# A change to a kernel

A Trainium2 kernel in Tile. Each change is traced through the code before it is run; then its result is given, and at the end why.

## The inputs

From the reference program:

~~~python
D_MODEL = 2048
BATCH = 1
SEQ = 256
DEPTH = 1
BRANCH_WIDTH = 1024
N_BRANCH = 3
A_HEADS = 8
A_KV_HEADS = 2
A_HEAD_DIM = 128
A_WIDTH = A_HEADS * A_HEAD_DIM
IDX_HEADS = 16
IDX_DIM = 64
TOPK_MAX = 256
IDX_SCALE = (IDX_DIM ** -0.5) * (IDX_HEADS ** -0.5)
A_SCALE = A_HEAD_DIM ** -0.5
B_HEADS = 8
B_Q_RANK = 512
B_KV_RANK = 256
B_NOPE = 128
B_ROPE = 64
B_QK_DIM = B_NOPE + B_ROPE
B_V = 128
B_WIDTH = B_HEADS * B_V
B_SCALE = B_QK_DIM ** -0.5
ROPE_THETA = 10000.0
N_MEM = 256
C_HEADS = 4
C_HEAD_DIM = 256
C_WIDTH = C_HEADS * C_HEAD_DIM
C_SCALE = C_HEAD_DIM ** -0.5
REL_BUCKETS = 32
REL_MAX_DIST = 128
Q_BLOCK = 128
EPS = 1e-6
IN_SIZES = (
    A_WIDTH,
    A_KV_HEADS * A_HEAD_DIM,
    A_KV_HEADS * A_HEAD_DIM,
    A_WIDTH,
    IDX_HEADS * IDX_DIM,
    IDX_DIM,
    IDX_HEADS,
    B_Q_RANK,
    B_KV_RANK,
    B_ROPE,
    B_WIDTH,
    C_WIDTH,
    C_WIDTH,
    N_BRANCH * D_MODEL,
)
IN_WIDTH = int(sum(IN_SIZES))
D_HGRN = D_MODEL // 2
CHUNK = 64
def setup_inputs(seed=0):
    out = dict(first_inputs(seed))
    for name, value in second_inputs(seed + 1).items():
        if name != "x":
            out[name + "_2"] = value
    return out
def setup_inputs(seed=0):
    import zlib
    import numpy as np
    out = dict(_drawn_inputs(seed))
    spreads = {}
    factors = {'norm_g': 3.949,
     'mem_norm_g': 8.0,
     'a_q_norm_g': 8.0,
     'a_k_norm_g': 8.0,
     'b_q_lat_norm_g': 8.0,
     'b_kv_lat_norm_g': 8.0,
     'b_q_norm_g': 8.0,
     'b_k_norm_g': 8.0,
     'c_q_norm_g': 8.0,
     'c_k_norm_g': 8.0,
     'hgrn_norm_w_2': 200.0,
     'ffn_norm_w_2': 83.983,
     'final_norm_w_2': 23.709,
     'rel_bias': 2.855,
     'attn_norm_w_2': 8.0}
    for name, (base, spread) in spreads.items():
        noise = np.random.default_rng([zlib.crc32(name.encode()), seed]).standard_normal(out[name].shape)
        drawn = base * np.exp(spread * noise) if base else spread * noise
        out[name] = __import__('jax').numpy.asarray(drawn.astype(out[name].dtype))
    for name, factor in factors.items():
        out[name] = (out[name] * factor).astype(out[name].dtype)
    return out
~~~

## The kernel

This version passes the check below. Parts that the changes do not touch are left out, as marked.

~~~python
import math
from collections import deque
from contextlib import ExitStack
import numpy as np
import concourse.bass as bass
import concourse.tile as tile
from concourse import mybir
F32 = mybir.dt.float32
F32R = mybir.dt.float32r
I32 = mybir.dt.int32
AF = mybir.ActivationFunctionType
ALU = mybir.AluOpType
AX = mybir.AxisListType
P = 128
S = 256
D = 2048
EPS = 1e-6
NEG = 1e30
SENT = float(np.finfo(np.float32).min)
A_SCALE = 128 ** -0.5
B_SCALE = 192 ** -0.5
C_SCALE = 256 ** -0.5
IDX_SCALE = (64 ** -0.5) * (16 ** -0.5)
KG = 2
RAW = 5
LA = 3
NSLOT = 30
WARM = 3
def thresholds():
    return [0 if b == 0 else (b if b <= 16 else math.ceil(16 * 8 ** ((b - 16) / 16) - 1e-9))
            for b in range(32)]
def shape_constants():
    c = {}
    c["k_ident"] = np.eye(P, dtype=np.float32)
    t = np.arange(P)
    tri = np.where(t[None, :] <= t[:, None], 0.0, -1.0).astype(np.float32)
    c["k_causal"] = np.concatenate([tri, np.zeros((P, P), np.float32), tri], 1)
    lev = []
# ... lines 39 to 45 left out
    k5[:, 0] = np.tile(thr, 4)
    for b in range(4):
        k5[32 * b:32 * b + 32, 1 + b] = 1.0
    c["k_bucket"] = k5
    inv = np.float32(1) / np.power(np.float32(10000), np.arange(0, 64, 2, dtype=np.float32) / np.float32(64))
    c["k_freq"] = np.tile(inv.astype(np.float32)[None], (P, 1))
    return c
MARKS = []
NOTES = {}
def note(ins):
    import sys
    f = sys._getframe(2)
    NOTES[ins.ins.name if hasattr(ins, "ins") else ins.name] = f"{f.f_code.co_name}:{f.f_lineno}<{f.f_back.f_code.co_name}:{f.f_back.f_lineno}"
class Slots:
    def __init__(self, pool, n):
        self.pool, self.free, self.of, self.peak, self.n = pool, deque(range(n)), {}, 0, n
    def get(self, shape, dtype, name):
        assert self.free, f"no slot for {name}: " + " ".join(sorted(v[2] for v in self.of.values()))
        i = self.free.popleft()
        t = self.pool.tile([P, 1024], dtype, name=name, tag=f"u{i}")
        n = math.prod(shape[1:])
        assert n <= 1024
        v = t[:, :n]
        if len(shape) == 3:
            v = v.rearrange("p (a b) -> p a b", a=shape[1])
        elif len(shape) == 4:
            v = v.rearrange("p (a b c) -> p a b c", a=shape[1], b=shape[2])
        self.of[id(v)] = (v, i, name)
        self.peak = max(self.peak, self.n - len(self.free))
        return v
    def put(self, *vs):
        for v in vs:
            self.free.append(self.of.pop(id(v))[1])
class Job:
    def __init__(self, name, xk, w, n0, n, evac, ks=None, needs=None, xw=None):
        self.name, self.xk, self.w, self.n0, self.n, self.evac = name, xk, w, n0, n, evac
        self.ks = ks
        self.needs = needs or {}
        self.xw = xw
class Builder:
    def __init__(self, nc, tc, I, out, ctx):
        self.nc, self.tc, self.I, self.out = nc, tc, I, out
        pool = lambda name, bufs, **k: ctx.enter_context(tc.tile_pool(name=name, bufs=bufs, **k))
# ... lines 89 to 92 left out
        self.pw = pool("work", 2)
# ... lines 94 to 96 left out
        self.slots = Slots(pool("slots", 1), NSLOT)
# ... lines 98 to 103 left out
    def cols(ap):
        return math.prod(ap.shape[1:])
    def act(self, out, in_, func=AF.Copy, **k):
        self.debt["a"] += self.cols(out) * 1.04e-3 + 0.2
        self.nc.scalar.activation(out, in_, func, **k)
    def tt(self, out, a, b, op, eng="v"):
        self.debt[eng] += self.cols(out) * (1.04e-3 if eng == "v" else 2.3e-3) + 0.08
        (self.nc.vector if eng == "v" else self.nc.gpsimd).tensor_tensor(out, a, b, op=op)
    def ts(self, out, a, s1, s2=None, op0=ALU.mult, op1=None, eng="v"):
        self.debt[eng] += self.cols(out) * 1.04e-3 + 0.08
        k = {} if op1 is None else {"op1": op1}
        (self.nc.vector if eng == "v" else self.nc.gpsimd).tensor_scalar(out, a, s1, s2, op0=op0, **k)
    def stt(self, out, a, s, b, op0, op1):
        self.debt["v"] += self.cols(out) * 1.04e-3 + 0.08
        self.nc.vector.scalar_tensor_tensor(out, a, s, b, op0=op0, op1=op1)
    def red(self, out, in_, op=ALU.add, negate=None):
        self.debt["v"] += self.cols(in_) * 1.04e-3 + 0.08
        k = {} if negate is None else {"negate": negate}
        self.nc.vector.tensor_reduce(out, in_, axis=AX.X, op=op, **k)
    def copy(self, out, in_, eng="v"):
        if eng == "a":
            self.act(out, in_)
        else:
            self.debt["v"] += self.cols(out) * 1.04e-3 + 0.08
            self.nc.vector.tensor_copy(out, in_)
    def mm(self, out, lhsT, rhs, start=True, stop=True):
        self.debt["p"] += self.cols(rhs) * 1.67e-3
        ins = self.nc.tensor.matmul(out, lhsT, rhs, start=start, stop=stop)
        note(ins)
    def tr(self, out, in_):
        self.debt["p"] += 0.107
        k = in_.shape[0]
        ins = self.nc.tensor.transpose(out, in_, self.ident if k == P else self.ident[:k, :k])
        note(ins)
    def ps(self):
        return self.psp.tile([P, 512], F32, name="sp")
    def work(self, shape, name, dtype=F32, bufs=None):
        if bufs is None and math.prod(shape[1:]) == 512:
            t = self.pw.tile([P, 512], dtype, name=name, tag="t2", bufs=6)
            if len(shape) == 3:
                t = t.rearrange("p (a b) -> p a b", a=shape[1])
            elif len(shape) == 4:
                t = t.rearrange("p (a b c) -> p a b c", a=shape[1], b=shape[2])
            return t
        return self.pw.tile(shape, dtype, name=name, tag=name, **({} if bufs is None else {"bufs": bufs}))
    def const(self, shape, name, dtype=F32):
        return self.pc.tile(shape, dtype, name=name, tag=name)
    def rstd(self, out, ss, width):
        n = self.cols(ss)
        t = self.work([P, 16], "rs_t", bufs=4)[:, :n]
        self.ts(t, ss, 1.0 / width, EPS, ALU.mult, ALU.add)
        self.debt["g"] += 2.0
        self.nc.gpsimd.tensor_tensor(out, t, self.cneg[:, :n], op=ALU.pow)
    def add(self, gen, urgent=False):
        (self.urgent if urgent else self.lanes).append([gen, 0])
    def done(self, ev):
        self.events.add(ev)
    def wait(self, *evs):
        while not all(e in self.events for e in evs):
            yield 1
    def _advance(self, lane):
        if lane[1] > 0:
            lane[1] -= 1
        if lane[1] > 0:
            return True
        try:
            r = next(lane[0])
            lane[1] = r
            return True
        except StopIteration:
            return False
    def side(self, force=False):
        self.urgent = [l for l in self.urgent if self._advance(l)]
        for l in list(self.lanes):
            if not force and max(self.debt["a"], self.debt["v"]) > 1.6:
                break
            if not self._advance(l):
                self.lanes.remove(l)
        for e, s in (("a", 1.5), ("v", 1.4), ("g", 2.6), ("p", 9.0)):
            self.debt[e] = max(0.0, self.debt[e] - s)
    def force(self, ev):
        n = 0
        while ev not in self.events:
            self.side(True)
            n += 1
            assert n < 3000, f"{ev} never comes"
    def drive(self):
# ... lines 191 to 202 left out
        for i in range(n):
            while d < min(n, i + LA + RAW):
# ... lines 205 to 207 left out
                r = self.praw.tile([P, KG, 512], F32, name="raw")[:, :len(ks), :j.n]
# ... lines 209 to 211 left out
            while s < min(n, i + LA + 1):
                j, _, ks, _, _ = chunks[s]
                r = raws.pop(s)
                wh = self.ph.tile([P, KG, 512], F32R, name="wh")[:, :len(ks), :j.n]
                wl = self.pl.tile([P, KG, 512], F32R, name="wl")[:, :len(ks), :j.n]
# ... lines 217 to 223 left out
            if first:
                pts = [self.pacc.tile([P, 512], F32, name="acc")[:, :j.n] for _ in range(2)]
            wh, wl = whs.pop(i)
            for part in range(2):
                for kk, k in enumerate(ks):
                    hi, lo = j.xk(k)
                    for t in range(2):
# ... lines 231 to 236 left out
                        else:
                            nc.tensor.matmul(pts[t], a, wl[:, kk], start=False, stop=last and kk == len(ks) - 1)
            if last:
                j.evac(pts)
            self.side()
    def gen_T(self, src, hi, lo, g=None, ev=None, free=(), nk=4):
        banks = []
        for b in range(nk // 2):
            p = self.ps()
            for jj in range(2):
                for t in range(2):
                    self.tr(p[:, jj * 256 + t * P:jj * 256 + (t + 1) * P], src(t, 2 * b + jj))
            banks.append(p)
        yield 1
        for b, p in enumerate(banks):
            if g is None:
                h, l = hi[:, 2 * b:2 * b + 2, :].rearrange("p a b -> p (a b)"), lo[:, 2 * b:2 * b + 2, :].rearrange("p a b -> p (a b)")
                self.act(h, p)
                self.tt(l, p, h.bitcast(F32), ALU.subtract)
            else:
                for jj in range(2):
                    j = 2 * b + jj
                    self.act(hi[:, j, :], p[:, jj * 256:(jj + 1) * 256], AF.Copy, scale=g(j))
                for jj in range(2):
                    j = 2 * b + jj
                    self.stt(lo[:, j, :], p[:, jj * 256:(jj + 1) * 256], g(j), hi[:, j, :].bitcast(F32), ALU.mult, ALU.subtract)
        if free:
            self.slots.put(*free)
        if ev:
            self.done(ev)
    def evac_scaled(self, dst, rs):
        def f(pts):
            n = pts[0].shape[1]
            self.act(dst[:, 0, :n], pts[0], AF.Copy, scale=rs[:, 0:1])
            self.ts(dst[:, 1, :n], pts[1], rs[:, 1:2])
        return f
    def hilo(self, nk, name):
        hs = [self.slots.get([P, 4, 256], F32R, f"{name}h{i}") for i in range(nk // 4)]
        ls = [self.slots.get([P, 4, 256], F32R, f"{name}l{i}") for i in range(nk // 4)]
        return hs, ls
    @staticmethod
    def xk(hs, ls):
        return lambda k: (hs[k // 4][:, k % 4, :], ls[k // 4][:, k % 4, :])
    def head_ss(self, out, src, groups, width):
        sq = self.work([P, 1024], "sq", bufs=1)[:, :groups * width].rearrange("p (g w) -> p g w", g=groups)
        self.act(sq, src, AF.Square)
        self.red(out, sq)
    def attend(self, rounds):
        st = {}
        def s0(r):
            L = self.ps().rearrange("p (j s) -> p j s", j=2)
            r["logits"](L)
            r["L"] = L
        def s1(r):
            ns, L = r["ns"], r.pop("L")
            src = L[:, :, :ns]
            if r["add"] is not None:
                lg = self.work([P, 2, 256], "lg")[:, :, :ns]
                self.tt(lg, src, r["add"], ALU.add)
                src = lg
            nm = self.work([P, 2], "nm")
            sm = self.work([P, 2], "sm", bufs=4)
            self.red(nm, src, ALU.max, True)
            p = self.work([P, 2, 256], "prob")
            for j in range(2):
                self.act(p[:, j, :ns], src[:, j, :], AF.Exp, bias=nm[:, j:j + 1], accum_out=sm[:, j:j + 1])
            r["P"], r["sm"] = p, sm
        def s2(r):
            p, nst = r.pop("P"), r["ns"] // P
            pt = self.ps().rearrange("p (j b t) -> p j b t", j=2, b=2)
            for j in range(2):
                for b in range(nst):
                    self.tr(pt[:, j, b, :], p[:, j, b * P:(b + 1) * P])
            r["PT"] = pt
        def s3(r):
            pt, nst = r.pop("PT"), r["ns"] // P
            sb = self.work([P, 2, 2, P], "pT")
            self.act(sb[:, :, :nst, :], pt[:, :, :nst, :])
            r["PTs"] = sb
        def s4(r):
            sb, nst, dv = r.pop("PTs"), r["ns"] // P, r["dv"]
            o = self.ps()[:, :2 * dv].rearrange("p (j d) -> p j d", j=2)
            for j in range(2):
                for b in range(nst):
                    self.mm(o[:, j, :], sb[:, j, b, :], r["v"](j, b), start=b == 0, stop=b == nst - 1)
            r["O"] = o
        def s5(r):
            o, dv = r.pop("O"), r["dv"]
            rs = self.work([P, 2], "rsum")
            self.nc.vector.reciprocal(rs, r.pop("sm"))
            self.tt(r["out"], o, rs.unsqueeze(2).to_broadcast([P, 2, dv]), ALU.mult)
        stages = [s0, s1, s2, s3, s4, s5]
        for n in range(len(rounds) + len(stages) - 1):
            for i in reversed(range(len(stages))):
                if 0 <= n - i < len(rounds):
                    stages[i](rounds[n - i])
            yield 1
    def constants(self):
        nc, I = self.nc, self.I
        self.ident = self.const([P, P], "ident")
        nc.scalar.dma_start(self.ident, I["k_ident"])
        self.vr0 = self.slots.get([P, P], F32, "vr0")
        nc.scalar.dma_start(self.vr0[:16], I["mem_norm_g"][0].rearrange("(k p) -> k p", p=P))
        self.cneg = self.const([P, 16], "cneg")
        nc.vector.memset(self.cneg, -0.5)
        self.vT0 = self.const([P, 16], "vT0")
    def constants2(self):
        nc, I = self.nc, self.I
# ... lines 345 to 352 left out
        for n, r in rows:
            src = I[n][0]
            if n == "conv_w_2":
                src = src.rearrange("j (k p) -> (j k) p", p=P)
            else:
                src = src[:r * P].rearrange("(k p) -> k p", p=P)
            nc.gpsimd.dma_start(vr[o:o + r, :], src)
            self.vcol[n] = o
            o += r
# ... lines 362 to 367 left out
        gpe = self.const([P, 2, 64], "gpe")
        for i, n in enumerate(("b_q_norm_g", "b_k_norm_g")):
            nc.gpsimd.dma_start(gpe[:, i, :], I[n][0, 128:192].partition_broadcast(P))
        rel = self.const([P, 2, 8], "rel")
# ... lines 372 to 409 left out
        self.ts(kk, kk, magic, op0=ALU.add)
# ... lines 411 to 458 left out
        dl = self.const([P, 8], "dl")
        self.tt(dl, rel[:, 0, :], rel[:, 1, :], ALU.subtract)
        db = tmp[:, 0:224]
        self.nc.vector.memset(db, 0.0)
# ... lines 463 to 466 left out
        self.copy(self.dbh, db)
        self.tt(self.dbl, db, self.dbh.bitcast(F32), ALU.subtract)
        self.slots.put(tmp, tmi)
        self.done("bucket")
    def warm(self):
        z = self.work([P, 512], "warm")
        self.nc.vector.memset(z, 0.0)
        p = self.ps()
        for _ in range(WARM):
            self.nc.tensor.matmul(p[:, :256], z[:, :P], z[:, :256], start=True, stop=True)
        y = self.work([P, 512], "warm")
        self.act(y[:, :8], z[:, :8], AF.Square)
        p = self.ps()
        self.nc.tensor.transpose(p[:, :16], self.vr0[:16], self.ident[:16, :16])
        self.copy(self.vT0, p[:, :16])
        self.slots.put(self.vr0)
    def gen_in(self, src, name, g0, r, hs, ls, at, every):
        tiles = [self.slots.get([P, 2, 512], F32, f"{name}{c}") for c in range(4)]
        def load(c):
            self.nc.sync.dma_start(tiles[c], src[:, c * 512:(c + 1) * 512].rearrange("(b p) n -> p b n", p=P))
            self.done(f"{name}L{c}")
        if at < 0:
            load(0)
        for c in range(1 if at < 0 else 0, 4):
            self.pre.setdefault(max(at, 0) + every * c, []).append(lambda c=c: load(c))
        yield 0
        ss = self.const([P, 2, 4], f"ss_{name}")
        for c in range(4):
            t = tiles[c]
            yield from self.wait(f"{name}L{c}")
            yield from self.gen_T(lambda b, j: t[:, b, j * P:(j + 1) * P], hs[c], ls[c],
                                  g=lambda j: (self.vT0 if g0 is None else self.vT)[:, (g0 or 0) + 4 * c + j:(g0 or 0) + 4 * c + j + 1], ev=f"{name}T{c}")
            yield 1
            for b in range(2):
                sq = self.work([P, 1024], "sq", bufs=1)[:, :512]
                self.act(sq, t[:, b, :], AF.Square, accum_out=ss[:, b, c:c + 1])
            self.slots.put(t)
        s2 = self.const([P, 2], f"s2_{name}")
        self.red(s2, ss)
        self.rstd(r, s2, D)
        self.done(f"r_{name}")
    def gen_cT(self, blk, tag, g, dst, ev):
        ss = self.work([P, 2, 2], "ss4", bufs=4)
        for t in range(2):
            self.head_ss(ss[:, t, :], blk[:, t, :].rearrange("p (h w) -> p h w", h=2), 2, 256)
            yield 1
        rs = self.work([P, 2, 2], "rs4", bufs=4)
        self.rstd(rs.rearrange("p a b -> p (a b)"), ss.rearrange("p a b -> p (a b)"), 256)
        for t in range(2):
            v = blk[:, t, :].rearrange("p (h w) -> p h w", h=2)
            self.tt(v, v, rs[:, t, :].unsqueeze(2).to_broadcast([P, 2, 256]), ALU.mult, "g")
        yield 3
        banks = []
        for b in range(2):
            p = self.ps()
            for jj in range(2):
                for t in range(2):
                    self.tr(p[:, jj * 256 + t * P:jj * 256 + (t + 1) * P], blk[:, t, (2 * b + jj) * P:(2 * b + jj + 1) * P])
            banks.append(p)
        self.slots.put(blk)
        yield 1
        for b, p in enumerate(banks):
            self.act(dst[:, 2 * b, :], p[:, :256], AF.Copy, scale=g[:, 0:1])
            self.ts(dst[:, 2 * b + 1, :], p[:, 256:], g[:, 1:2])
        self.done(ev)
    def gen_C(self):
        sl = self.slots
# ... lines 534 to 543 left out
        rounds = []
        for b in range(2):
            for t in range(2):
                def logits(L, b=b, t=t):
                    for j in range(2):
                        for d in range(2):
                            self.mm(L[:, j, :], self.cqT[b][:, 2 * j + d, t * P:(t + 1) * P], self.ckT[b][:, 2 * j + d, :], start=d == 0, stop=d == 1)
# ... lines 551 to 556 left out
    def gen_bias(self):
        yield from self.wait("bucket")
        sl = self.slots
        self.bias = [sl.get([P, 8, P], F32, "bias0"), sl.get([P, 4, 256], F32, "bias1a"), sl.get([P, 4, 256], F32, "bias1b")]
        nc = self.nc
        dram = [self.pd.tile([8 * P, P * (i + 1)], F32, name=f"biasd{i}", tag=f"biasd{i}") for i in range(2)]
        def steps(G):
            ns = P * (G // 8 + 1)
            m = sl.get([P, 4, 256], F32R, "stepm")
            for j in range(4):
                g = 4 * G + j
                self.ts(m[:, j, :ns], self.posS[:, :ns], self.ptile[:, g:g + 1], None, ALU.is_le, eng="g")
            return m
# ... lines 570 to 596 left out
        sl = self.slots
# ... lines 598 to 628 left out
        for tt in (1, 0):
# ... lines 630 to 634 left out
            def s0(r):
                p = self.ps().rearrange("p (j s) -> p j s", j=nh)
                for i, h in enumerate(r["h"]):
                    hp, e = h // 2, h % 2
                    self.mm(p[:, i, :], iqT[hp // 4][64 * e:64 * e + 64, hp % 4, tt * P:(tt + 1) * P], ikT[64 * e:64 * e + 64, :ns])
                r["p"] = p
            def s1(r):
                z = self.work([P, 512], "relu")
                self.act(z, r.pop("p").rearrange("p j s -> p (j s)"), AF.Relu)
                r["z"] = z.rearrange("p (j s) -> p j s", j=nh)
            def s2(r):
                z = r.pop("z")
                for i, h in enumerate(r["h"]):
                    self.stt(acc, z[:, i, :], iw[:, tt, h:h + 1], cm if first[0] else acc, ALU.mult, ALU.add)
                    first[0] = False
# ... lines 650 to 657 left out
        for tt in (1, 0):
# ... lines 659 to 681 left out
        banks = []
# ... lines 683 to 696 left out
    def gen_A(self):
        sl = self.slots
# ... lines 699 to 703 left out
        for b in range(2):
# ... lines 705 to 707 left out
            sl.put(self.aq[b])
        yield from self.wait("bias")
        for i, x in enumerate(self.bias):
            ns = P if i == 0 else 256
            nh = 8 if i == 0 else 4
            for h in range(0, nh, 4):
                self.tt(x[:, h:h + 4, :], x[:, h:h + 4, :], self.am[min(i, 1)].unsqueeze(1).to_broadcast([P, 4, ns]), ALU.add, "g")
                yield 0
        self.o["a"] = [sl.get([P, 2, 512], F32, f"oa{b}") for b in range(2)]
        rounds = []
        for b in range(2):
            for t in range(2):
                for q in range(2):
                    def logits(L, b=b, t=t, q=q):
                        ns = P * (t + 1)
                        for j in range(2):
                            h = 2 * q + j
                            self.mm(L[:, j, :ns], qT[b][:, h, t * P:(t + 1) * P], kT[:, b, :ns])
                    rounds.append(dict(logits=logits, ns=P * (t + 1), dv=P,
                                       add=self.bias[0][:, 4 * b + 2 * q:4 * b + 2 * q + 2, :] if t == 0 else self.bias[1 + b][:, 2 * q:2 * q + 2, :],
                                       v=lambda j, st, b=b: self.akav[:, st, 256 + b * P:256 + (b + 1) * P],
                                       out=self.o["a"][b][:, t, 2 * q * P:(2 * q + 2) * P].rearrange("p (j d) -> p j d", j=2)))
        yield from self.attend(rounds)
        sl.put(*qT, kT, self.ctile, self.akav, *self.bias)
        self.done("o_a")
    def gen_lat(self):
        sl = self.slots
# ... lines 735 to 738 left out
        yield from self.gen_T(lambda t, j: mA[:, t, 80 + j * P:80 + (j + 1) * P] if j < 3 else mB[:, t, :P],
                              self.lqh, self.lql, g=lambda j: self.vT[:, gl + j:gl + j + 1], ev="latq")
        yield from self.gen_T(lambda t, j: mB[:, t, (1 + j) * P:(2 + j) * P], self.lkh, self.lkl,
                              g=lambda j: self.vT[:, gk + j:gk + j + 1], ev="latk", nk=2)
        sq = self.const([P, 2, 2], "sslat")
        skv = self.const([P, 2], "sskv")
        self.skpe = self.const([P, 2], "skpe")
        for t in range(2):
            def sqr(src, acc):
                w = self.work([P, 1024], "sq", bufs=1)[:, :src.shape[1]]
                self.act(w, src, AF.Square, accum_out=acc)
            sqr(mA[:, t, 80:464], sq[:, t, 0:1])
            sqr(mB[:, t, 0:128], sq[:, t, 1:2])
            sqr(mB[:, t, 128:384], skv[:, t:t + 1])
            sqr(mB[:, t, 384:448], self.skpe[:, t:t + 1])
        s1 = self.const([P, 2], "sq1")
        self.red(s1, sq)
        self.rstd(self.rq, s1, 512)
        self.rstd(self.rkv, skv, 256)
# ... lines 758 to 770 left out
    def gen_B(self):
        sl = self.slots
# ... lines 773 to 777 left out
        ct, sw = self.rope["q"]
        bc = lambda a, h: a.unsqueeze(2).to_broadcast([P, 2, h, a.shape[-1]])
        for b in range(4):
            yield from self.wait(f"uq{b}")
            x = self.uq[b].rearrange("p t (h w) -> p t h w", h=2)
            ss = self.work([P, 2, 4], "ss8", bufs=4)[:, 0, :]
            rs = self.work([P, 2, 4], "rs8", bufs=4)[:, 0, :]
            self.head_ss(ss, x.rearrange("p t h w -> p (t h) w"), 4, 192)
            self.rstd(rs, ss, 192)
# ... lines 787 to 837 left out
        rounds = []
        for b in range(4):
            for t in range(2):
                def logits(L, b=b, t=t):
                    ns = P * (t + 1)
                    for j in range(2):
                        h = 2 * (b % 2) + j
                        self.mm(L[:, j, :ns], qTn[b // 2][:, h, t * P:(t + 1) * P], kTn[b // 2][:, h, :ns], True, False)
                        self.mm(L[:, j, :ns], qTp[j][:, b, t * P:(t + 1) * P], kTp[:, b, :ns], False, True)
# ... lines 847 to 852 left out
    def block1(self):
        nc, I, sl = self.nc, self.I, self.slots
# ... lines 855 to 868 left out
        def start():
            yield from gmem
            yield from self.wait("vT")
            yield from gx
        self.add(start(), urgent=True)
# ... lines 874 to 876 left out
        jobs = self.jobs
        def block(store, ev, shape, rs, need=None):
            def evac(pts):
                if need:
                    self.force(need)
                t = sl.get(shape, F32, ev)
                store.append(t)
                self.evac_scaled(t, rs)(pts)
                self.done(ev)
            return evac
# ... lines 887 to 891 left out
                def e3(pts, e=e):
                    e(pts)
                    sl.put(*memh, *meml)
# ... lines 895 to 903 left out
        def e_mA(pts):
            self.mA = sl.get([P, 2, 464], F32, "mA")
            self.evac_scaled(self.mA, self.r1)(pts)
            self.done("ikw")
        def e_mB(pts):
            self.mB = sl.get([P, 2, 448], F32, "mB")
            self.evac_scaled(self.mB, self.r1)(pts)
            self.done("mB")
            self.lqh, self.lql = (sl.get([P, 4, 256], F32R, n) for n in ("lqh", "lql"))
            self.lkh, self.lkl = (sl.get([P, 2, 256], F32R, n) for n in ("lkh", "lkl"))
            self.add(self.gen_lat(), urgent=True)
        jobs.append(Job("mA", xk, w_in, 3584, 464, e_mA, k16))
        jobs.append(Job("mB", xk, w_in, 4048, 448, e_mB, k16))
        def e_ak(pts):
            self.akav = sl.get([P, 2, 512], F32, "akav")
            self.evac_scaled(self.akav, self.r1)(pts)
            self.done("akav")
# ... lines 921 to 934 left out
                def later():
                    yield 2
                    yield from self.gen_T(lambda t, j: o[:, t, j * P:(j + 1) * P], h, l, ev=f"u{n}{b}", free=(o,))
# ... lines 938 to 941 left out
        def g_evac(cb, n):
            def evac(pts):
                s = sl.get([P, 2, 512], F32, "sg")
                for t in range(2):
                    self.act(s[:, t, :], pts[t], AF.Sigmoid, scale=self.r1[:, t:t + 1])
                gate[cb, n] = s
                if cb == 3 and n == 2:
                    sl.put(*xh, *xl)
            return evac
        def y_evac(cb, n):
            def evac(pts):
# ... lines 953 to 959 left out
                    else:
                        y = self.work([P, 512], "yt")
                        self.tt(y, pts[t], s[:, t, :], ALU.mult)
                        self.tt(m[:, t, :], m[:, t, :], y, ALU.add, "g" if not (cb == 3 and n == 2) else "v")
                sl.put(s)
                if n == 2:
                    h, l = sl.get([P, 4, 256], F32R, f"mgh{cb}"), sl.get([P, 4, 256], F32R, f"mgl{cb}")
                    mT[cb] = (h, l)
                    def later():
                        yield 1
                        yield from self.gen_T(lambda t, j: m[:, t, j * P:(j + 1) * P], h, l, ev=f"mT{cb}", free=(m,))
                    self.add(later(), urgent=True)
                if cb == 3:
                    for b in range(2):
                        sl.put(*uT.pop(("cab"[n], b)))
            return evac
        mT = {}
        def latent_jobs():
            self.uq, self.kv = [], []
# ... lines 979 to 983 left out
                    def e4(pts, e=e):
                        e(pts)
                        sl.put(self.lqh, self.lql)
# ... lines 987 to 990 left out
            for b in range(4):
                e = block(self.kv, f"ukv{b}", [P, 2, 512], self.rkv, "lat")
                if b == 3:
                    def e5(pts, e=e):
                        e(pts)
                        sl.put(self.lkh, self.lkl)
# ... lines 997 to 999 left out
                jobs.append(Job(f"ukv{b}", lk, I["w_b_ukv"][0], b * 512, 512, e_, list(range(2)), {0: ["latk"]}))
        for i, nm in enumerate("cab"):
            n = "abc".index(nm)
            if nm == "a":
                latent_jobs()
            off = {"c": 6544, "a": 1536, "b": 4496}[nm]
            for b in range(2):
                jobs.append(Job(f"z{nm}{b}", xk, w_in, off + b * 512, 512, z_evac(nm, b), k16))
            for cb in range(4):
                jobs.append(Job(f"g{cb}{n}", xk, w_in, 7568 + n * 2048 + cb * 512, 512, g_evac(cb, i), k16))
                jobs.append(Job(f"y{cb}{n}", lambda k, nm=nm: (uT[nm, k // 4][0][:, k % 4, :], uT[nm, k // 4][1][:, k % 4, :]),
                                I["w_branch"][0, n], cb * 512, 512, y_evac(cb, i), list(range(8)),
                                {0: [f"u{nm}0"], 2: [f"u{nm}1"]} if cb == 0 else None))
        self.x1 = []
        self.h2 = []
# ... lines 1015 to 1017 left out
            def evac(pts):
                xr = sl.get([P, 2, 512], F32, "xres")
                nc.sync.dma_start(xr, I["x"][0][:, cb * 512:(cb + 1) * 512].rearrange("(b p) n -> p b n", p=P))
                x1 = sl.get([P, 2, 512], F32, f"x1{cb}")
                self.x1.append(x1)
                for t in range(2):
                    self.tt(x1[:, t, :], pts[t], xr[:, t, :], ALU.add)
                sl.put(xr)
                self.x_next(x1, cb, ssp, self.r2, self.h2, lambda j: self.vT[:, 16 + 4 * cb + j:17 + 4 * cb + j], "h2")
                if cb == 3:
                    for v in mT.values():
                        sl.put(*v)
            return evac
        for cb in range(4):
            jobs.append(Job(f"wo{cb}", lambda k: (mT[k // 4][0][:, k % 4, :], mT[k // 4][1][:, k % 4, :]), I["w_out"][0], cb * 512, 512, o_evac(cb),
                            k16, {2 * c: [f"mT{c}"] for c in range(4)} if cb == 0 else None))
    def x_next(self, x, cb, ssp, r, store, g, name):
        sl = self.slots
        h, l = sl.get([P, 4, 256], F32R, f"{name}h{cb}"), sl.get([P, 4, 256], F32R, f"{name}l{cb}")
        store.append((h, l))
        def later():
            yield 1
            yield from self.gen_T(lambda t, j: x[:, t, j * P:(j + 1) * P], h, l, g=g, ev=f"{name}{cb}")
            for t in range(2):
                sq = self.work([P, 1024], "sq", bufs=1)[:, :512]
                self.act(sq, x[:, t, :], AF.Square, accum_out=ssp[:, t, cb:cb + 1])
            if cb == 3:
                yield 1
                s2 = self.const([P, 2], f"s2{name}")
                self.red(s2, ssp)
                self.rstd(r, s2, D)
                self.done(f"r_{name}")
        self.add(later(), urgent=True)
    def gen_hgrn(self, hf):
        sl = self.slots
        arr = {}
        banks = []
        for nm in "fb":
            yield from self.wait(f"hz{nm}{hf}")
            yield 1
            z = self.hz[hf][nm]
            nf, nk = sl.get([P, 4, 256], F32, f"nf{nm}{hf}"), sl.get([P, 4, 256], F32, f"nk{nm}{hf}")
            arr[nm] = (nf, nk)
            for b in range(2):
                p = self.ps()
                for jj in range(2):
                    for t in range(2):
                        self.tr(p[:, jj * 256 + t * P:jj * 256 + (t + 1) * P], z[:, t, (2 * b + jj) * P:(2 * b + jj + 1) * P])
                yield 1
                mn, mx, e = self.work([P, 512], "hmn"), self.work([P, 512], "hmx"), self.work([P, 512], "he")
                self.ts(mn, p, 0.0, None, ALU.min)
                self.ts(mx, p, 0.0, None, ALU.max)
                self.tt(e, mn, mx, ALU.subtract, "g")
                self.act(e, e, AF.Exp)
                self.act(e, e, AF.Ln, bias=1.0)
                fl = lambda a: a[:, 2 * b:2 * b + 2, :].rearrange("p a b -> p (a b)")
                self.tt(fl(nf), e, mn, ALU.subtract, "g")
                self.tt(fl(nk), e, mx, ALU.add, "g")
            sl.put(z)
        yield from self.wait(f"hzq{hf}")
        yield 1
        z = self.hz[hf]["q"]
        q = sl.get([P, 4, 256], F32, f"q{hf}")
        for b in range(2):
            p = self.ps()
            for jj in range(2):
                for t in range(2):
                    self.tr(p[:, jj * 256 + t * P:jj * 256 + (t + 1) * P], z[:, t, (2 * b + jj) * P:(2 * b + jj + 1) * P])
            yield 1
            self.copy(q[:, 2 * b:2 * b + 2, :].rearrange("p a b -> p (a b)"), p, "a" if b else "v")
        sl.put(z)
        (PfX, RKf), (RbX, PKb) = arr["f"], arr["b"]
        Q, K = sl.get([P, 4, 256], F32, f"hQ{hf}"), sl.get([P, 4, 256], F32, f"hK{hf}")
        sc = sl.get([P, 2, 4, P], F32, f"hsc{hf}")
        if hf == 0:
            self.levels = sl.get([P, 7, P], I32, "levels")
            self.nc.gpsimd.dma_start(self.levels, self.I["k_levels"])
        flat = lambda a: a.rearrange("p h t -> p (h t)")
        self.act(flat(K), flat(RKf), AF.Exp, scale=-1.0)
        self.act(flat(Q), flat(PKb), AF.Exp, scale=-1.0)
        self.tt(flat(K), flat(K), flat(Q), ALU.add)
        yield 2
        def scores(q_):
            out = []
            for t in range(2):
                p = self.ps().rearrange("p (h t) -> p h t", h=4)
                for h in range(4):
                    self.mm(p[:, h, :], K[:, h, t * P:(t + 1) * P], q_[:, h, t * P:(t + 1) * P])
                out.append(p)
            return out
# ... lines 1108 to 1112 left out
        for li in range(8):
# ... lines 1114 to 1116 left out
            nb = 4 * 256 // (2 * m)
            self.act(vQ[:, :, 0, :], vRb[:, :, 0, :], AF.Exp, scale=-1.0)
            self.act(vQ[:, :, 1, :], vPf[:, :, 1, :], AF.Exp, scale=-1.0)
            self.tt(flat(Q), flat(Q), flat(q), ALU.mult)
            self.act(vK[:, :, 0, :], vRK[:, :, 0, :], AF.Exp, scale=-1.0)
            self.act(vK[:, :, 1, :], vPK[:, :, 1, :], AF.Exp, scale=-1.0)
            if li < 7:
                bc = lambda a: a.to_broadcast([P, nb, m])
# ... lines 1125 to 1175 left out
        sl = self.slots
# ... lines 1177 to 1180 left out
        banks = []
# ... lines 1182 to 1204 left out
        banks = []
# ... lines 1206 to 1221 left out
        nc, I, sl, jobs = self.nc, self.I, self.slots, self.jobs
# ... lines 1223 to 1227 left out
        self.hv, self.ho, self.cu, self.cb, self.mixT = {}, {}, {}, {}, {}
# ... lines 1229 to 1253 left out
        def u_evac(hf):
            def evac(pts):
                c = cc.pop(hf)
                for t in range(2):
                    self.stt(c[:, t, :], pts[t], self.r2[:, t:t + 1], c[:, t, :], ALU.mult, ALU.mult)
                self.cu[hf] = c
                self.done(f"cu{hf}")
                self.mixT[2 + hf] = (sl.get([P, 4, 256], F32R, f"mixh{2 + hf}"), sl.get([P, 4, 256], F32R, f"mixl{2 + hf}"))
                self.add(self.gen_conv(hf), urgent=True)
            return evac
# ... lines 1264 to 1274 left out
                def later():
                    yield 1
                    yield from self.gen_T(lambda t, j: o[:, t, j * P:(j + 1) * P], h, l, g=lambda j: self.vT[:, c + j:c + j + 1],
                                          ev=f"mix{hf}", free=(o,))
# ... lines 1279 to 1285 left out
        for hf in range(2):
            for kind, off in (("f", 1024), ("b", 2048), ("q", 0), ("v", 3072)):
                seq.append((f"p{kind}{hf}", off + hf * 512, p_evac(kind, hf)))
        for hf in range(2):
            seq += [(f"pc{hf}", 6144 + hf * 512, p_evac("c", hf)), (f"ph{hf}", 7168 + hf * 512, u_evac(hf)),
                    (f"pb{hf}", 5120 + hf * 512, p_evac("g", hf))]
        for hf in range(2):
# ... lines 1293 to 1299 left out
        def o_evac(cb):
            def evac(pts):
                x = self.x1[cb]
                for t in range(2):
                    self.tt(x[:, t, :], pts[t], x[:, t, :], ALU.add)
                c = self.vcol["ffn_norm_w_2"] + 4 * cb
                self.x_next(x, cb, ssp, self.r3, self.h3, lambda j: self.vT[:, c + j:c + j + 1], "h3")
                if cb == 3:
                    for v in mixT.values():
                        sl.put(*v)
            return evac
        ks = list(range(8, 16)) + list(range(8))
        for cb in range(4):
            jobs.append(Job(f"w2{cb}", lambda k: (mixT[k // 4][0][:, k % 4, :], mixT[k // 4][1][:, k % 4, :]), I["w_out_2"][0], cb * 512, 512, o_evac(cb),
                            ks, {0: ["mix2"], 2: ["mix3"], 4: ["mix0"], 6: ["mix1"]} if cb == 0 else None))
    def gen_hgrn_w(self, hf):
        if hf == 1:
            yield from self.wait("ho0")
        yield from self.gen_hgrn(hf)
    def ffn(self):
        nc, I, sl, jobs = self.nc, self.I, self.slots, self.jobs
# ... lines 1321 to 1327 left out
        def g_evac(j):
            def evac(pts):
                if j == 0:
                    self.force("r_h3")
                s = sl.get([P, 2, 512], F32, "sg")
                for t in range(2):
                    self.act(s[:, t, :], pts[t], AF.Silu, scale=self.r3[:, t:t + 1])
                sg[j] = s
            return evac
# ... lines 1337 to 1343 left out
                def later():
                    yield 1
                    yield from self.gen_T(lambda t, k: s[:, t, k * P:(k + 1) * P], h, l, ev=f"aT{j}", free=(s,))
# ... lines 1347 to 1351 left out
        def d_evac(half, cb):
            def evac(pts):
                x = self.x1[cb]
                if half == 1 and cb == 0:
                    for i in range(2):
                        g = sl.get([P, 1024], F32, f"gf{i}")
                        nc.gpsimd.dma_start(g, I["final_norm_w_2"][i * 1024:(i + 1) * 1024].partition_broadcast(P))
                        self.gf.append(g)
                for t in range(2):
                    self.tt(x[:, t, :], pts[t], x[:, t, :], ALU.add)
                    if half == 1:
                        sq = self.work([P, 1024], "sq", bufs=1)[:, :512]
                        self.act(sq, x[:, t, :], AF.Square, accum_out=self.ssf[:, t, cb:cb + 1])
                if half == 1 and cb < 3:
                    g = self.gf[cb // 2][:, (cb % 2) * 512:(cb % 2) * 512 + 512]
                    for t in range(2):
                        self.tt(x[:, t, :], x[:, t, :], g, ALU.mult, "g")
                if half == 0 and cb == 3:
                    for v in aT.values():
                        sl.put(*v)
                    aT.clear()
            return evac
        ak = lambda k: (aT[k // 4][0][:, k % 4, :], aT[k // 4][1][:, k % 4, :])
        for half, js in enumerate((range(6), range(6, 11))):
            for j in js:
                jobs.append(Job(f"fg{j}", xk, wg, j * 512, 512, g_evac(j), k16, {2 * c: [f"h3{c}"] for c in range(4)} if j == 0 else None))
                jobs.append(Job(f"fu{j}", xk, wg, 5632 + j * 512, 512, u_evac(j), k16))
            ks = list(range(4 * js[0], 4 * js[-1] + 4))
            for cb in range(4):
                jobs.append(Job(f"fd{half}{cb}", ak, wd, cb * 512, 512, d_evac(half, cb), ks,
                                {2 * i: [f"aT{j}"] for i, j in enumerate(js)} if cb == 0 else None))
    def finish(self):
        nc = self.nc
# ... lines 1385 to 1389 left out
        for cb in (3, 0, 1, 2):
            x = self.x1[cb]
            for t in range(2):
# ... lines 1393 to 1396 left out
                else:
                    self.ts(x[:, t, :], x[:, t, :], r[:, t:t + 1])
                (nc.sync if t else nc.scalar).dma_start(out[t * P:(t + 1) * P, cb * 512:(cb + 1) * 512], x[:, t, :])
def build(nc, tc, I, out):
# ... lines 1401 to 1412 left out
_INS = ["x", "mem", "positions", "rel_bias", "norm_g", "mem_norm_g", "w_in", "a_q_norm_g", "a_k_norm_g",
# ... lines 1414 to 1416 left out
_OUT = (1, 256, 2048)
def kernel(**inputs):
# ... lines 1419 to 1421 left out
    arrays, I = {}, {}
# ... lines 1423 to 1426 left out
    for key, a in arrays.items():
        ap = nc.dram_tensor(key, a.shape, mybir.dt.from_np(a.dtype), kind="ExternalInput").ap()
        name = key[3:-5]
        I[name] = ap
        if name.endswith("gate_up_2") or name.endswith("down_2"):
            I[name[:-2]] = ap
    out = nc.dram_tensor("out_0_dram", _OUT, F32, kind="ExternalOutput").ap()
# ... lines 1434 to 1438 left out
~~~

## The check

Each version is built for the chip and then run in the instruction-level simulator with its race detector on. The run must end, and the outputs must be finite and agree with the reference within bounds. A version can fail by a data race, a semaphore race, a deadlock, NaN or inf, wrong values, a read of memory that it has not written, or a refusal by the build. The simulator fills memory that was never written with NaN and refuses most reads of bytes that still belong to an earlier tile. Tile gives a tile its slot at its first write; tiles of one tag take their slots in the order in which the code first writes them, while other ready work may be reordered; a deadlock over slots is found when the kernel is built.

## Change 1, to the kernel above

~~~diff
--- before.py
+++ after.py
@@ -26,6 +26,7 @@
 LA = 3
 NSLOT = 30
 WARM = 3
+T2 = 5
 def thresholds():
     return [0 if b == 0 else (b if b <= 16 else math.ceil(16 * 8 ** ((b - 16) / 16) - 1e-9))
             for b in range(32)]
@@ -139,7 +140,7 @@
         return self.psp.tile([P, 512], F32, name="sp")
     def work(self, shape, name, dtype=F32, bufs=None):
         if bufs is None and math.prod(shape[1:]) == 512:
-            t = self.pw.tile([P, 512], dtype, name=name, tag="t2", bufs=6)
+            t = self.pw.tile([P, 512], dtype, name=name, tag="t2", bufs=T2)
             if len(shape) == 3:
                 t = t.rearrange("p (a b) -> p a b", a=shape[1])
             elif len(shape) == 4:
@@ -278,7 +279,7 @@
     def xk(hs, ls):
         return lambda k: (hs[k // 4][:, k % 4, :], ls[k // 4][:, k % 4, :])
     def head_ss(self, out, src, groups, width):
-        sq = self.work([P, 1024], "sq", bufs=1)[:, :groups * width].rearrange("p (g w) -> p g w", g=groups)
+        sq = self.work([P, 768], "sq", bufs=1)[:, :groups * width].rearrange("p (g w) -> p g w", g=groups)
         self.act(sq, src, AF.Square)
         self.red(out, sq)
     def attend(self, rounds):
@@ -297,7 +298,7 @@
             nm = self.work([P, 2], "nm")
             sm = self.work([P, 2], "sm", bufs=4)
             self.red(nm, src, ALU.max, True)
-            p = self.work([P, 2, 256], "prob")
+            p = self.work([P, 2, 256], "prob", bufs=3)
             for j in range(2):
                 self.act(p[:, j, :ns], src[:, j, :], AF.Exp, bias=nm[:, j:j + 1], accum_out=sm[:, j:j + 1])
             r["P"], r["sm"] = p, sm
@@ -326,10 +327,11 @@
             self.nc.vector.reciprocal(rs, r.pop("sm"))
             self.tt(r["out"], o, rs.unsqueeze(2).to_broadcast([P, 2, dv]), ALU.mult)
         stages = [s0, s1, s2, s3, s4, s5]
-        for n in range(len(rounds) + len(stages) - 1):
+        at = [0, 1, 3, 4, 5, 6]
+        for n in range(len(rounds) + at[-1]):
             for i in reversed(range(len(stages))):
-                if 0 <= n - i < len(rounds):
-                    stages[i](rounds[n - i])
+                if 0 <= n - at[i] < len(rounds):
+                    stages[i](rounds[n - at[i]])
             yield 1
     def constants(self):
         nc, I = self.nc, self.I
@@ -498,7 +500,7 @@
                                   g=lambda j: (self.vT0 if g0 is None else self.vT)[:, (g0 or 0) + 4 * c + j:(g0 or 0) + 4 * c + j + 1], ev=f"{name}T{c}")
             yield 1
             for b in range(2):
-                sq = self.work([P, 1024], "sq", bufs=1)[:, :512]
+                sq = self.work([P, 768], "sq", bufs=1)[:, :512]
                 self.act(sq, t[:, b, :], AF.Square, accum_out=ss[:, b, c:c + 1])
             self.slots.put(t)
         s2 = self.const([P, 2], f"s2_{name}")
@@ -745,7 +747,7 @@
         self.skpe = self.const([P, 2], "skpe")
         for t in range(2):
             def sqr(src, acc):
-                w = self.work([P, 1024], "sq", bufs=1)[:, :src.shape[1]]
+                w = self.work([P, 768], "sq", bufs=1)[:, :src.shape[1]]
                 self.act(w, src, AF.Square, accum_out=acc)
             sqr(mA[:, t, 80:464], sq[:, t, 0:1])
             sqr(mB[:, t, 0:128], sq[:, t, 1:2])
@@ -966,7 +968,7 @@
                     h, l = sl.get([P, 4, 256], F32R, f"mgh{cb}"), sl.get([P, 4, 256], F32R, f"mgl{cb}")
                     mT[cb] = (h, l)
                     def later():
-                        yield 1
+                        yield 1 if cb == 3 else 2
                         yield from self.gen_T(lambda t, j: m[:, t, j * P:(j + 1) * P], h, l, ev=f"mT{cb}", free=(m,))
                     self.add(later(), urgent=True)
                 if cb == 3:
@@ -1039,7 +1041,7 @@
             yield 1
             yield from self.gen_T(lambda t, j: x[:, t, j * P:(j + 1) * P], h, l, g=g, ev=f"{name}{cb}")
             for t in range(2):
-                sq = self.work([P, 1024], "sq", bufs=1)[:, :512]
+                sq = self.work([P, 768], "sq", bufs=1)[:, :512]
                 self.act(sq, x[:, t, :], AF.Square, accum_out=ssp[:, t, cb:cb + 1])
             if cb == 3:
                 yield 1
@@ -1051,29 +1053,42 @@
     def gen_hgrn(self, hf):
         sl = self.slots
         arr = {}
-        banks = []
-        for nm in "fb":
+        fl2 = lambda a, b: a[:, 2 * b:2 * b + 2, :].rearrange("p a b -> p (a b)")
+        Q, K = sl.get([P, 4, 256], F32, f"hQ{hf}"), sl.get([P, 4, 256], F32, f"hK{hf}")
+        for nm, e in (("f", Q), ("b", K)):
             yield from self.wait(f"hz{nm}{hf}")
             yield 1
             z = self.hz[hf][nm]
             nf, nk = sl.get([P, 4, 256], F32, f"nf{nm}{hf}"), sl.get([P, 4, 256], F32, f"nk{nm}{hf}")
             arr[nm] = (nf, nk)
+            banks = []
             for b in range(2):
                 p = self.ps()
                 for jj in range(2):
                     for t in range(2):
                         self.tr(p[:, jj * 256 + t * P:jj * 256 + (t + 1) * P], z[:, t, (2 * b + jj) * P:(2 * b + jj + 1) * P])
-                yield 1
-                mn, mx, e = self.work([P, 512], "hmn"), self.work([P, 512], "hmx"), self.work([P, 512], "he")
-                self.ts(mn, p, 0.0, None, ALU.min)
-                self.ts(mx, p, 0.0, None, ALU.max)
-                self.tt(e, mn, mx, ALU.subtract, "g")
-                self.act(e, e, AF.Exp)
-                self.act(e, e, AF.Ln, bias=1.0)
-                fl = lambda a: a[:, 2 * b:2 * b + 2, :].rearrange("p a b -> p (a b)")
-                self.tt(fl(nf), e, mn, ALU.subtract, "g")
-                self.tt(fl(nk), e, mx, ALU.add, "g")
+                banks.append(p)
             sl.put(z)
+            yield 1
+            for b, p in enumerate(banks):
+                self.ts(fl2(nf, b), p, 0.0, None, ALU.min)
+                self.ts(fl2(nk, b), p, 0.0, None, ALU.max)
+            for b in range(2):
+                self.tt(fl2(e, b), fl2(nf, b), fl2(nk, b), ALU.subtract, "g")
+            yield 1
+        yield 1
+        flat = lambda a: a.rearrange("p h t -> p (h t)")
+        self.act(flat(Q), flat(Q), AF.Exp)
+        yield 1
+        self.act(flat(K), flat(K), AF.Exp)
+        self.act(flat(Q), flat(Q), AF.Ln, bias=1.0)
+        yield 1
+        self.act(flat(K), flat(K), AF.Ln, bias=1.0)
+        for nm, e in (("f", Q), ("b", K)):
+            nf, nk = arr[nm]
+            self.tt(flat(nf), flat(e), flat(nf), ALU.subtract, "g")
+            self.tt(flat(nk), flat(e), flat(nk), ALU.add, "g" if nm == "f" else "v")
+            yield 1
         yield from self.wait(f"hzq{hf}")
         yield 1
         z = self.hz[hf]["q"]
@@ -1087,12 +1102,10 @@
             self.copy(q[:, 2 * b:2 * b + 2, :].rearrange("p a b -> p (a b)"), p, "a" if b else "v")
         sl.put(z)
         (PfX, RKf), (RbX, PKb) = arr["f"], arr["b"]
-        Q, K = sl.get([P, 4, 256], F32, f"hQ{hf}"), sl.get([P, 4, 256], F32, f"hK{hf}")
         sc = sl.get([P, 2, 4, P], F32, f"hsc{hf}")
         if hf == 0:
             self.levels = sl.get([P, 7, P], I32, "levels")
             self.nc.gpsimd.dma_start(self.levels, self.I["k_levels"])
-        flat = lambda a: a.rearrange("p h t -> p (h t)")
         self.act(flat(K), flat(RKf), AF.Exp, scale=-1.0)
         self.act(flat(Q), flat(PKb), AF.Exp, scale=-1.0)
         self.tt(flat(K), flat(K), flat(Q), ALU.add)
@@ -1360,7 +1373,7 @@
                 for t in range(2):
                     self.tt(x[:, t, :], pts[t], x[:, t, :], ALU.add)
                     if half == 1:
-                        sq = self.work([P, 1024], "sq", bufs=1)[:, :512]
+                        sq = self.work([P, 768], "sq", bufs=1)[:, :512]
                         self.act(sq, x[:, t, :], AF.Square, accum_out=self.ssf[:, t, cb:cb + 1])
                 if half == 1 and cb < 3:
                     g = self.gf[cb // 2][:, (cb % 2) * 512:(cb % 2) * 512 + 512]
~~~

### Trace

1. Hunks in order.
 - `T2 = 5`: the shared work tag "t2" goes from 6 to 5 buffers of 2048 bytes per partition.
 - Every printed "sq" tile goes from [P, 1024] to [P, 768], one buffer.
 - "prob" gets `bufs=3`, so it leaves "t2" for its own tag.
 - `attend` staggers its stages with `at = [0, 1, 3, 4, 5, 6]`.
 - The mT `later` yields 2 except at cb 3.
 - `gen_hgrn` takes slots Q and K first, holds two "sp" banks over a yield, and computes min, max and softplus in nf, nk, Q and K. The tiles hmn, hmx and he go.

2. Work-pool bytes. "t2" loses 2048, "sq" loses 1024, and "prob" adds 3 × 2 × 256 × 4 / 2 = 3 × 2048 = 6144. The net growth is 3072 bytes per partition, provided that no left-out line still asks for a larger "sq". The removed hmn, hmx and he were 512-wide with default buffers, so they lived in "t2" and free no tag of their own. The remaining pools are partly left out, so no total can be formed. The growth is small, and no overflow follows from it.

3. Does 768 hold every "sq" view? `gen_B` asks for 4 groups of 192, exactly 768. `gen_cT` asks for 2 × 256 = 512. `gen_in`, `x_next` and `d_evac` slice 512. `gen_lat` slices 384, 128, 256 and 64. A caller of `head_ss` in `gen_A` or `gen_head128` is left out. A call over 8 groups of 128 would need 1024, but no printed line makes one.

4. Stage arithmetic in `attend`. For 8 rounds the loop runs n = 0..13. Round 0 meets s0 at 0, s1 at 1, s2 at 3, s3 at 4, s4 at 5, s5 at 6. Round 7 meets s5 at n = 13, the last trip. With 4 rounds the last trip is n = 9, also s5 of round 3. No stage is dropped or run twice, and the keys "L", "P", "PT", "PTs" and "O" are each stored before they are popped.

5. Is "prob" deep enough? At step n, s2 reads round n-3 and then s1 makes round n-1. Rounds n-2 and n-1 stay live, which is two of three buffers. If a second attend lane ran beside it, four could be live in code order. The fourth exp would then wait for transposes of the first, and those depend on an exp already written.

6. "sm" has `bufs=4` and now lives from s1 at +1 to s5 at +6. At n = 5, s1 makes the tile of round 4 while rounds 0 to 3 are live, because s5 of round 0 comes at n = 6. Five are wanted and four exist. Before the change, s5 of round 0 ran at n = 5 ahead of s1 of round 4, so four sufficed. Is this a cycle?

7. Following it: exp of round 4 on ScalarE waits for the release of sm 0. The readers of sm 0 end with `self.nc.vector.reciprocal(rs, r.pop("sm"))`. That reciprocal needs only the accumulated sum of round 0 and an "rsum" buffer, and both are available. VectorE work written ahead of it in round 4 is the add and the max, and neither reads sm 4. The reciprocal does not need O. So exp 4 waits for reciprocal 0, which waits for exp 0, finished long before.

8. A later trip: exp 6 needs reciprocal 2. Taking "rsum" at its default two buffers, reciprocal 2 needs the multiply of round 0, which needs O 0. O 0 was written in s4 at n = 5, ahead of exp 4 in that step, and depends on P 0 and PT 0. Every edge points to a lower round. The PSUM held meanwhile is one L, one PT and one O, three as before. The shortage costs a stall and closes no cycle. gen_C has four rounds and never reaches the fifth tile.

9. "t2" at five. In `attend`, lg (when allocated) dies within s1, and pT spans s3 to s4, one yield. The prob tile that formerly spanned a yield has left, and so have the three hgrn tiles. "relu" spans a step, and "yt" and "warm" are short. Demand falls by more than the one buffer taken away.

10. mT delay. `yield 1 if cb == 3 else 2` parses as a yield of the conditional value. `_advance` counts 2 down to 1 and then resumes, one `side()` later than before. A following g job has 16 / KG = 8 chunks, each with a `side()`, so m is returned before the next y evacuation needs much. Events `mT{c}` still arrive.

11. `gen_hgrn` values. For z = 3: nf = 0, nk = 3, e = -3, then ln(1 + exp(-3)). nf becomes e - 0 and nk becomes e + 3, the same as the old formulas. For z = -3: nf = -3 and nk = 0, giving e + 3 and e. The in-place outputs use the identical access pattern as their input. Each half b writes columns 2b and 2b+1, so both halves are filled before `flat` reads all 1024.

12. Operand legality. VectorE `ts` reads PSUM p and writes an SBUF slot; GpSimd touches only nf, nk, Q and K in SBUF. The Trainium skill's PSUM page bars GpSimd from PSUM, and the banks are read only by `self.ts`. ScalarE's Exp and Ln are the functions used before.

13. Lifetimes. Q is read as e before `self.act(flat(K), ...)` and `self.act(flat(Q), ...)` rewrite both, and Tile tracks that reuse. `sl.put(z)` follows the tracing of all transposes. `flat` moves earlier and stays bound. `fl` is gone, and no printed later line uses it.

14. PSUM banks: two banks across one yield, as `gen_T` and `scores` already take. Their readers follow in the same lane and need no later bank. The "sp" depth is left out.

15. Slots. Q and K are now taken before `wait(f"hzf{hf}")`. For hf 1, `gen_hgrn_w` first waits for "ho0". For hf 0, the moment the lane is added is left out. If it starts during block1, two of 30 slots are held early, and `assert self.free` could fire. In the later score phase the same tiles plus sc, q and levels are live, so the local peak of `gen_hgrn` does not rise. This cannot be closed from the printed lines.

16. Weighing: no race, stale read or wrong value follows. The riskiest new access is the fifth sm tile, closed by the reciprocal depending on sm alone. What stays open is the early taking of Q and K, a possible builder assertion, and after it a hidden wide "sq" view. The forecast is a pass with moderate confidence.

Verdict before the run: it passes the check (chance of passing: 69 in 100).

### Result

The version deadlocked.

~~~text
DeadlockException: Deadlock detected!
Tile bqp0_4713 (needed by I-4715, InstMemset from kernel.py::778) is waiting for a slot of tag 'u12' of pool 'slots' (bufs=1); all of that tag's slots are held by bias0_1122.
Tile raw_4146 (needed by I-4147, InstDMACopy from kernel.py::210) is waiting for a slot of tag 'raw' (without tag= or offset=, a tile's tag is its name) of pool 'raw' (bufs=5); all of that tag's slots are held by raw_3963, raw_3994, raw_4026, raw_4060, raw_4102.
Tile sm_4094 (needed by I-4097, InstActivation from kernel.py::109) is waiting for a slot of tag 'sm' (without tag= or offset=, a tile's tag is its name) of pool 'work' (bufs=4); all of that tag's slots are held by sm_3955, sm_3986, sm_4018, sm_4052.
Tile sp_4130 (needed by I-4131, InstMatmult from kernel.py::137) is waiting for a slot of tag 'sp' (without tag= or offset=, a tile's tag is its name) of pool 'side' (bufs=4); all of that tag's slots are held by sp_4081, sp_4086, sp_4099, sp_4125.
If the tiles on a line above must be live at the same time, raise bufs= for their tag or give some of them another tag.
  line 1447, in kernel: with tile.TileContext(nc) as tc:
~~~

## Trying a fix

Step 6 counts the shortage and steps 7 and 8 wrongly clear it. The "sm" line of the message names the exp of round 4, waiting while rounds 0 to 3 hold all four buffers. `at` ending in 6 sets this off: s5 of round 0 moved from n = 5, ahead of s1 of round 4, to n = 6, one `side()` later. Between them `drive` writes a chunk's weight conversion; its left-out lines likely queue ScalarE work behind that exp, and VectorE work needing it ahead of reciprocal 0. That closes the cycle. The five "raw" tiles then stay unconverted, "sp" keeps O 0, and bias0 keeps u12 from bqp0. Five sums live from s1 to s5 need five buffers; raising `bufs` there keeps the new stagger.

~~~diff
--- before.py
+++ after.py
@@ -297,5 +297,5 @@
                 src = lg
             nm = self.work([P, 2], "nm")
-            sm = self.work([P, 2], "sm", bufs=4)
+            sm = self.work([P, 2], "sm", bufs=5)
             self.red(nm, src, ALU.max, True)
             p = self.work([P, 2, 256], "prob", bufs=3)
~~~

With five buffers the sum of round 4 has a slot at n = 5, and round 5 reuses that of round 0 at n = 6, after s5 has written its reciprocal. The tile holds two fp32 values per partition, so the added space is tiny. Left open are two lanes in `attend` at once, the early Q and K slots, and two hgrn banks beside two of `gen_T` in four "sp" buffers. A pass is more likely than not. Chance of passing: 77 in 100.

The patched version passed the check.

The run confirms that five buffers are enough; it does not print which engine work held the reciprocal back, which the try guessed from left-out lines. The patched version was not run on a chip. The patch cures the fault and keeps the whole change, giving up only the space of one more small tile. Computing the reciprocal in `s4` would also free the sum before round 4 takes its own; that was not tried.

## Why change 1 failed

A tile keeps its slot from its first write to its last use, so a tag needs as many slots as are live in code order, unless the late reader can run without anything queued behind the blocked writer. Here it could not. Before the change, `reversed` put `s5` of round 0 ahead of `s1` of round 4 in the same step, so `bufs=4` sufficed.

On a chip. The build stops while the instructions are being ordered, so no program exists and nothing reaches a chip.

The trace in hindsight. Step 6 counted correctly: "Five are wanted and four exist." Step 7 went wrong in dismissing it. It listed the VectorE work ahead of the reciprocal as "the add and the max", looking at `attend` alone, and took the reciprocal to be free to run before exp 4.

Step 8's "Every edge points to a lower round" omits the weight chunk that is written between the two, which is the likely missing link, and "closes no cycle" is false: the build found a deadlock. Step 16 repeats the error when it calls the fifth sm tile "closed by the reciprocal depending on sm alone".

Step 15's worry, the early Q and K slots, is not what stopped this build: the patched version keeps those lines and passes. In step 2 the "/ 2" is a slip: 3 × 2 × 256 × 4 is already 6144, so its total and the net of 3072 stand.

To carry over. When pipeline stages are spread further apart, recount each tag from its first write to its last reader in code order. If the next tile is wanted before that reader is written, do not dismiss the shortage as a stall without tracing the other work issued between the two.
